# A change to a kernel

A Trainium2 kernel in raw Bass. Each change is traced through the code before it is run; then its result is given, and at the end why.

## The inputs

From the reference program:

~~~python
D_MODEL = 1024
BATCH = 1
SEQ = 512
DEPTH = 2
CTX_LEN = 256
GRID_W = 64
EPS = 1e-6
A_WIDTH = D_MODEL // 4
A_HEADS = 4
A_HEAD_DIM = A_WIDTH // A_HEADS
CHUNK = 128
B_WIDTH = D_MODEL // 2
B_HEADS = 4
B_V_DIM = B_WIDTH // B_HEADS
B_QK_DIM = B_V_DIM // 2
ROPE_AXIS_DIM = B_QK_DIM // 2
ROPE_THETA = 10000.0
Q_BLOCK = 128
C_WIDTH = D_MODEL // 4
C_CONV = 31
MIX_WIDTH = A_WIDTH + B_WIDTH + C_WIDTH
QK_COLS = B_HEADS * 2 * B_QK_DIM
COL_A = 0
COL_Q = COL_A + 2 * A_WIDTH
COL_K = COL_Q + QK_COLS
COL_V = COL_K + QK_COLS
COL_C = COL_V + B_WIDTH
IN_COLS = COL_C + 2 * C_WIDTH
D_FF = ((8 * D_MODEL // 3 + 127) // 128) * 128
FFN_CONV = 3
F32 = jnp.float32
HEAD_DIM = 64
A_HEADS_2 = 8
A_KV_HEADS = 2
A_GROUP = A_HEADS_2 // A_KV_HEADS
B_HEADS_2 = 8
NA_ROWS = 8
NA_COLS = 16
MLA_HEADS = 16
MLA_Q_LORA = 768
MLA_KV_LORA = 256
MLA_NOPE_DIM = 64
MLA_ROPE_DIM = 32
MLA_V_DIM = 64
D_FF_2 = 2816
CONV_WIDTH = 3
N_MOD = 6
DEEPNORM_ALPHA = (2 * DEPTH) ** 0.25
def setup_inputs(seed=0):
    out = dict(first_inputs(seed))
    for name, value in second_inputs(seed + 1).items():
        if name != "x":
            out[name + "_2"] = value
    return out
def setup_inputs(seed=0):
    import zlib
    import numpy as np
    out = dict(_drawn_inputs(seed))
    spreads = {}
    factors = {'ln_v_g': 3.447,
     'ln_v_b': 7.989,
     'b_s': 7.976,
     'q_norm_g': 6.572,
     'k_norm_g': 6.123,
     'subln_g': 2.703,
     'conv_b': 8.0,
     'ln_c_g': 4.355,
     'ln_c_b': 8.0,
     'ffn_conv_b': 5.193,
     'ctx_2': 8.0,
     'c_ctx_2': 4.069,
     'l0_q_gain_2': 8.0,
     'l0_k_gain_2': 8.0,
     'l0_rpb_2': 6.536,
     'l0_ln1_b_2': 2.817,
     'l0_conv_b_2': 8.0,
     'l0_ln2_b_2': 2.819,
     'l1_cq_gain_2': 8.0,
     'l1_ckv_gain_2': 8.0,
     'l1_w_uq_2': 5.805,
     'l1_ln1_b_2': 2.945,
     'l1_conv_b_2': 36.073,
     'l1_ln2_b_2': 2.876}
    for name, (base, spread) in spreads.items():
        noise = np.random.default_rng([zlib.crc32(name.encode()), seed]).standard_normal(out[name].shape)
        drawn = base * np.exp(spread * noise) if base else spread * noise
        out[name] = __import__('jax').numpy.asarray(drawn.astype(out[name].dtype))
    for name, factor in factors.items():
        out[name] = (out[name] * factor).astype(out[name].dtype)
    return out
~~~

## The kernel

This version passes the check below. Parts that the changes do not touch are left out, as marked.

~~~python
import math
from contextlib import ExitStack, contextmanager
import numpy as np
import concourse.bass as bass
from concourse import mybir
ALU = mybir.AluOpType
ACT = mybir.ActivationFunctionType
AX = mybir.AxisListType
F32 = mybir.dt.float32
F32R = mybir.dt.float32r
P = 128
D = 1024
DC = D // P
LAT, CTX = 512, 256
TOK = LAT + CTX
NTC = TOK // P
GRID_W = 64
EPS = 1e-6
FFC = 22
HFF = FFC // 2
# ... lines 21 to 25 left out
MASKED = -1e30
MODG = 6
# ... lines 28 to 44 left out
    row, col = (pos // GRID_W).astype(np.float32), (pos % GRID_W).astype(np.float32)
# ... lines 46 to 60 left out
    def __init__(self, name, w, kc, cols, toks, k0=0, m=P, regular=False):
        self.name, self.w, self.kc, self.cols, self.toks, self.k0, self.m = name, w, kc, cols, toks, k0, m
        self.regular = regular
        self.n = len(cols)
        self.t0 = None
def spans(toks):
    return [(0, LAT), (LAT, CTX)] if toks == TOK else [(0, toks)]
def build(nc, d, out):
    lin = []
    def add(*a, **k):
        x = Linear(*a, **k)
        x.t0 = sum(y.n for y in lin)
        lin.append(x)
        return x
    layers = []
    for blk in range(2):
        for l in range(2):
# ... lines 78 to 105 left out
            for half in range(2):
                up = []
                f0 = half * HFF
                up = add("up", (gate, val, f0), DC, list(range(2 * HFF)), [T] * (2 * HFF), regular=True)
                dn = add("down", down, HFF, [m * P for m in range(DC)], [T] * DC, k0=f0, regular=True)
# ... lines 111 to 115 left out
    ctx = ExitStack()
    with ctx:
        base = nc.sbuf_base
        arena = ctx.enter_context(nc.sbuf_tensor("arena", [P, (nc.sbuf_usable_end - base - 64) // 4], F32))
        at = [(base + 31) // 32 * 32]
        def place(name, shape, dt=F32, offset=None):
            nbytes = 4 * int(np.prod(shape[1:]))
            if offset is None:
                offset = at[0]
                at[0] += (nbytes + 31) // 32 * 32
            return nc.alloc_sbuf_tensor_at(name, shape, dt, offset=offset)
# ... lines 127 to 132 stand in the diff
        BIG = place("BIG", [P, 22 * TOK])
        big = lambda c: BIG[:, c * TOK:(c + 1) * TOK]
        MH = place("MH", [P, HFF, TOK], F32R, big0)
        ML = place("ML", [P, HFF, TOK], F32R, big0 + HFF * TOK * 4)
# ... lines 137 to 143 left out
        pt0 = at[0]
        PT = place("PT", [P, NTC, LAT])
        vt0 = at[0]
        VT = place("VT", [P, NTC, 512])
        TMP = [place(f"TMP{i}", [P, TOK]) for i in range(3)]
        CST = place("CST", [P, CONST_COLS])
        ONES = place("ONES", [P, P])
# ... lines 151 to 163 stand in the diff
        YP = place("YP", [P, 2, YPW], F32, vt0)
        VTA = place("VTA", [P, NTC, 256], F32, pt0 + LAT * 8)
# ... lines 166 to 171 left out
        MW = [place(f"MW{i}", [P, DC, 1024], F32, big0 + i * 32768) for i in range(2)]
# ... lines 173 to 187 left out
        PS = [bank(f"PS{i}") for i in range(4)]
        LIN = PS[0:2]
        STAT, AUX = PS[2], PS[3]
        biasd = nc.dram_tensor("bias_rows", (64, 120 * 64), F32, kind="Internal").ap()
        def sem(name):
            return ctx.enter_context(nc.semaphore(name))
        class S:
            hi_ready = sem("hi_ready")
# ... lines 196 to 203 stand in the diff
            rope_landed = sem("rope_landed")
            swap_landed = sem("swap_landed")
            bias_filled = sem("bias_filled")
            bias_made = sem("bias_made")
            pe_step = sem("pe_step")
            act_step = sem("act_step")
# ... lines 210 to 221 stand in the diff
            std_ready = sem("std_ready")
            rs_free = sem("rs_free")
# ... lines 224 to 255 left out
            rope_free = sem("rope_free")
# ... lines 257 to 275 left out
            eps_ready = sem("eps_ready")
            silu_in = sem("silu_in")
# ... lines 278 to 283 stand in the diff
            return not isinstance(value, int) or value > 0
        class Walk:
# ... lines 286 to 290 left out
            def value(self, counts, sem):
                v = counts.get(sem, 0)
                if self.i is not None and self.per.get(sem):
                    v = self.i * self.per[sem] + v
                return v
            def seen(self, sem, n=1, lag=0):
                self.taken[sem] = self.taken.get(sem, 0) + n
                return self.value(self.taken, sem) - lag if self.taken[sem] > lag else 0
            def one(self, sem, at=None):
                if at is None:
                    self.made[sem] = self.made.get(sem, 0) + 1
                    at = self.value(self.made, sem)
                self.last = (sem, at)
                return 1
# ... lines 305 to 321 left out
        PARAMS = {}
        for li, L in enumerate(layers):
            l, rows = L["l"], []
            if L["blk"] == 0:
                v = lambda n: d[n][l]
                rows = [("b", v("b_mod"), 48), ("g1", v("norm1_g"), 8), ("g2", v("norm2_g"), 8), ("vg", v("ln_v_g"), 2),
# ... lines 328 to 334 stand in the diff
                rows = [("b", v("b_ada"), 48), ("n1g", v("ln1_g"), 8), ("n1b", v("ln1_b"), 8), ("n2g", v("ln2_g"), 8),
                        ("n2b", v("ln2_b"), 8), ("fb", v("conv_b"), 22)]
                if l == 0:
# ... lines 338 to 346 stand in the diff
                for n, ap, k in rr:
                    place_of[n] = (part, r)
# ... lines 349 to 352 left out
            PARAMS[li] = (place_of, loads)
        def par(li, n, c=0, parts=slice(0, P)):
            part, r = PARAMS[li][0][n]
# ... lines 356 to 361 stand in the diff
            return t[:, bass.ds(c, 1), sl].rearrange("p a n -> p (a n)")
        def tiles(w, x, body, per, tail=None):
            n = x.n
            trips = (n - 2) // 2
            if x.regular and trips > 1 and (n % 2 == 0):
                with w.loop(trips, per) as i:
                    if callable(tail):
                        w.last = tail(i * 2 + x.t0)
                    elif tail is not None:
                        w.last = (tail, w.value(w.made, tail))
                    for s in range(2):
                        body(i * 2 + s, i * 2 + (x.t0 + s), s)
                if callable(tail):
                    w.last = tail(x.t0 + 2 * trips)
                rest = range(2 * trips, n)
            else:
                rest = range(n)
            for j in rest:
                body(j, x.t0 + j, j % 2)
        @block.sync
        def _(sp):
            w = Walk(sp)
            def load(x, j, t, s):
                slot = (x.t0 + s) % 2
                if positive(t - 1):
                    sp.wait_ge(S.lo_ready, t - 1)
                if x.name == "up":
                    gate, val, f0 = x.w
                    src, c0 = (gate, val)[s % 2]
                    f = (j - s) // 2 if isinstance(j, int) else None
                    c = c0 + (f0 + f) * P if f is not None else None
                else:
                    src = x.w
                    c = x.cols[j] if isinstance(j, int) else j * P
                k0 = x.k0 * P
                rows = src[k0:k0 + x.kc * P, :].rearrange("(k p) m -> p k m", p=P)
# ... lines 398 to 404 stand in the diff
                        slot = (x.t0 + s) % 2
                        sp.wait_ge(S.lo_ready, i * 2 + (x.t0 + s - 1))
                        src, c0 = (gate, val)[s]
# ... lines 408 to 420 stand in the diff
            sp.wait_ge(S.out_landed, 16 * (LAT // P))
        @block.gpsimd
        def _(pool):
# ... lines 424 to 462 stand in the diff
                            pool.dma_start(BST[64 * e:64 * e + 64, c, :], d["b_s"][l, 2 * c + e].partition_broadcast(64))\
                                .then_inc(S.bst_landed, 16)
                    for h in range(4):
                        if h or l:
                            pool.wait_ge(S.ws_turned, w.seen(S.ws_turned))
# ... lines 468 to 493 stand in the diff
                    for h in range(8):
                        if h >= 2:
                            pool.wait_ge(S.bias_free, w.seen(S.bias_free, 4))
                        for half in range(2):
# ... lines 498 to 535 left out
        def _(pe):
# ... lines 537 to 539 left out
            def mm(o, a, b, start, stop):
                return pe.matmul(o, a, b, start=start, stop=stop)
            def tile(t, s, kc, m, toks, hi, lo):
# ... lines 543 to 547 left out
                for a, n in spans(toks):
                    o = LIN[slot][0:m, a:a + n]
                    for k in range(kc):
                        mm(o, SPH[slot][:, k, 0:m], hi[:, k, a:a + n], k == 0, False)
# ... lines 552 to 573 stand in the diff
                        pe.wait_ge(S.mean_in, w.seen(S.mean_in))
                        for a, n in spans(toks):
                            for k, c in enumerate(grp):
                                last = mm(AUX[:, a:a + n], ONES[:], chunk(c)[:, a:a + n], k == 0, k == len(grp) - 1)
                        last.then_inc(S.mean_done, w.one(S.mean_done))
                    for k, c in enumerate(grp):
                        if k == 0:
                            if before := w.seen(S.std_ready, 1, 1):
                                pe.wait_ge(S.std_ready, before)
# ... lines 583 to 608 left out
            def softmax_units(todo, before_unit=None, with_unit=None):
# ... lines 610 to 650 left out
                pe.wait_ge(S.o_free, w.taken[S.o_free])
# ... lines 652 to 686 stand in the diff
                    linear(L["w_in"], HH, HL)
                if blk == 0:
                    pe.wait_ge(S.tile_free, L["w_in"].t0 + 20)
# ... lines 690 to 693 left out
                    for h in range(4):
                        pe.wait_ge(S.ws_landed, 16 * (4 * l + h + 1))
                        if before := w.seen(S.ws_copied, 1, 1):
                            pe.wait_ge(S.ws_copied, before)
                        if h == 0:
                            turns_read()
                        pe.transpose(AUX[:, 0:P], WSN[:], IDENT).then_inc(S.ws_turned, w.one(S.ws_turned))
# ... lines 701 to 720 left out
                    pe.wait_ge(S.tile_free, L["w_in"].t0 + 18)
# ... lines 722 to 731 left out
                    pe.wait_ge(S.tile_free, L["w_in"].t0 + 9)
# ... lines 733 to 790 left out
                pe.wait_ge(S.tile_free, L["w_out"].t0 + 8)
                norm([range(DC)], T, blk == 1, lambda c: X[:, c, :])
                for half in range(2):
# ... lines 794 to 802 stand in the diff
            pe.wait_ge(S.final_x, w.seen(S.final_x))
            for j in range(LAT // P):
                if before := w.seen(S.out_copied, 1, 2):
                    pe.wait_ge(S.out_copied, before)
                ps = (STAT, AUX)[j % 2]
# ... lines 808 to 811 left out
        def _(act):
# ... lines 813 to 835 left out
            def linear(x, evac, per=None, tail=None):
                def body(j, t, s):
                    looped = None if isinstance(t, int) else (w.i, x.t0 + s)
                    split_next(t, x.t0 + s, x, looped)
                    evac(j, t, x.t0 + s)
                tiles(w, x, body, per or {}, tail or (lambda t: (S.hi_ready, t + 1)))
            def norm(groups, toks, chunk, dim, center=False):
                for grp in groups:
                    for c in grp:
                        if center:
                            act.wait_ge(S.centered, w.seen(S.centered))
                        if before := w.seen(S.sq_used, 1, 2):
                            act.wait_ge(S.sq_used, before)
                        slot = (w.taken[S.sq_used] - 1) % 2
                        act.wait_ge(*w.last)
                        act.activation(TMP[slot][:, 0:toks], chunk(c)[:, 0:toks], ACT.Square)\
                            .then_inc(S.sq_ready, w.one(S.sq_ready))
                    act.wait_ge(S.sq_used, w.taken[S.sq_used])
                    if before := w.seen(S.rs_free, 1, 1):
                        act.wait_ge(S.rs_free, before)
                    act.wait_ge(*w.last)
                    act.activation(TMP[2][:, 0:toks], STAT[:, 0:toks], ACT.Sqrt, scale=1.0 / dim, bias=EPSB)\
                        .then_inc(S.std_ready, w.one(S.std_ready))
            def make_h():
                for c in range(DC):
                    act.wait_ge(S.h_mid, w.seen(S.h_mid))
                    act.wait_ge(*w.last)
                    act.activation(HH[:, c, 0:w.toks], TMP[c % 2][:, 0:w.toks], ACT.Copy)\
                        .then_inc(S.h_hi, w.one(S.h_hi))
# ... lines 865 to 876 left out
            def softmax_units(todo, with_unit=None):
# ... lines 878 to 906 left out
                for n in range(len(todo) + 2):
# ... lines 908 to 913 left out
                    if 2 <= n and todo[n - 2][1] == todo[n - 2][0]["nq"] // P - 1 and blk == 1:
                        G = todo[n - 2][0]
# ... lines 916 to 925 left out
            split(0, 0, kc_of[0], m_of[0])
# ... lines 927 to 953 stand in the diff
                if blk == 0:
                    def evac(j, t, s):
                        c, toks = L["order"][j], L["w_in"].toks[j]
                        act.wait_ge(S.tile_done, t + 1)
# ... lines 958 to 988 left out
                    norm([(c,) for c in range(4, 8)], T, big, P)
# ... lines 990 to 996 stand in the diff
                        act.wait_ge(*w.last)
# ... lines 998 to 1006 left out
                else:
                    def evac(j, t, s):
                        act.wait_ge(S.tile_done, t + 1)
# ... lines 1010 to 1102 left out
        def _(dve):
# ... lines 1104 to 1122 left out
            def linear(x, evac, per=None, tail=None):
                def body(j, t, s):
                    if not isinstance(t, int):
                        split(t + 1, (x.t0 + s + 1) % 2, x.kc, P)
                    elif t + 1 < n_tiles:
                        split(t + 1, (t + 1) % 2, kc_of[t + 1], m_of[t + 1])
                    evac(j, t, x.t0 + s)
                tiles(w, x, body, per or {}, tail)
            def norm(groups, toks, chunk, dim, apply, center=False):
                RS = TMP[2]
                for grp in groups:
                    if center:
                        dve.wait_ge(S.mean_done, w.seen(S.mean_done))
                        for c in grp:
                            dve.wait_ge(*w.last)
                            dve.scalar_tensor_tensor(out=chunk(c)[:, 0:toks], in0=AUX[:, 0:toks], scalar=-1.0 / dim, in1=chunk(c)[:, 0:toks], op0=ALU.mult, op1=ALU.add)\
                                .then_inc(S.centered, w.one(S.centered))
                    dve.wait_ge(S.std_ready, w.seen(S.std_ready))
                    dve.wait_ge(*w.last)
                    dve.reciprocal(RS[:, 0:toks], RS[:, 0:toks]).then_inc(S.dve_step, w.one(S.dve_step))
                    apply(grp, RS)
                    dve.wait_ge(*w.last)
                    dve.memset(SM[:, 15:16], 0.0).then_inc(S.rs_free, w.one(S.rs_free))
# ... lines 1146 to 1249 left out
                        dve.tensor_tensor(HL[G["rows"], G["dst"], cols], o, HH[G["rows"], G["dst"], cols].bitcast(F32), ALU.subtract)\
# ... lines 1251 to 1260 left out
            def residual(x, which, T):
                def evac(j, t, s):
                    dve.wait_ge(S.tile_done, t + 1)
                    sp = spans(T)
                    for n, (a, k) in enumerate(sp):
# ... lines 1266 to 1269 left out
                        done = S.tile_free if last else S.dve_step
                        dve.scalar_tensor_tensor(out=xc, in0=LIN[s % 2][:, a:a + k], scalar=g, in1=xc, op0=ALU.mult, op1=ALU.add)\
# ... lines 1272 to 1282 stand in the diff
                if blk == 0:
                    dve.wait_ge(*w.last)
                    dve.tensor_tensor(LAM[:, 0:1], par(li, "lq1"), par(li, "lk1"), ALU.mult)\
                        .then_inc(S.dve_step, w.one(S.dve_step))
# ... lines 1287 to 1291 left out
                    dve.tensor_tensor(LAM[:, 4:5], LAM[:, 3:4], LAM[:, 2:3], ALU.subtract)\
                        .then_inc(S.dve_step, w.one(S.dve_step))
                    dve.wait_ge(*w.last)
                    lam_init = 0.8 - 0.6 * math.exp(-0.3 * l)
# ... lines 1296 to 1306 stand in the diff
                    for n in range(2):
                        sc = MOD[:, n, 24 * k + 8:24 * k + 16]
                        done = S.mod_ready if k == n == 1 else S.dve_step
                        if blk == 0:
                            pt, r = PARAMS[li][0][("g1", "g2")[k]]
                            dve.wait_ge(*w.last)
                            dve.scalar_tensor_tensor(out=MUL[:, k, n, :], in0=sc, scalar=1.0, in1=PCOL[:, pt, r:r + 8], op0=ALU.add, op1=ALU.mult)\
                                .then_inc(done, w.one(done))
                        else:
                            dve.wait_ge(*w.last)
                            dve.tensor_scalar(MUL[:, k, n, :], sc, 1.0, None, ALU.add).then_inc(done, w.one(done))
                dve.wait_ge(*w.last)
                def A(k):
# ... lines 1320 to 1326 stand in the diff
                        dve.wait_ge(S.in_copied, 8)
                    make_h(TOK, None, 0, A(0), B(0))
                if blk == 0:
                    taps = [(k, c) for c in range(2) for k in range(CONV) ]
# ... lines 1331 to 1336 stand in the diff
                            c = j - 2
                            dve.wait_ge(S.sig_done, w.seen(S.sig_done))
                            dve.wait_ge(*w.last)
                            sp = spans(T)
                            for n, (a, k) in enumerate(sp):
                                o = PAD + a + (PAD if n else 0)
                                dve.wait_ge(*w.last)
                                dve.tensor_tensor(YP[:, c, o:o + k], big(16 + c)[:, a:a + k], big(18 + c)[:, a:a + k], ALU.mult)\
                                    .then_inc(S.dve_step, w.one(S.dve_step))
# ... lines 1346 to 1359 left out
                    linear(L["w_in"], lambda j, t, s: conv_steps(j))
# ... lines 1361 to 1382 left out
                    dve.wait_ge(S.tile_free, L["w_in"].t0 + 20)
# ... lines 1384 to 1516 left out
                dve.wait_ge(S.tile_free, L["w_out"].t0 + 8)
# ... lines 1518 to 1539 left out
                for half in range(2):
                    up, dn = L["ffn"][half]
                    f0 = half * HFF
                    def gate_or_val(j, t, s):
# ... lines 1544 to 1546 left out
                        if (s - up.t0) % 2 == 0:
# ... lines 1548 to 1562 left out
                            dve.memset(SM[:, 14:15], 0.0).then_inc(S.tile_free, w.one(S.tile_free, t + 1))
                        else:
# ... lines 1565 to 1569 left out
                            dve.memset(SM[:, 14:15], 0.0).then_inc(S.tile_free, w.one(S.tile_free, t + 1))
                            dve.wait_ge(S.ffn_hi, w.seen(S.ffn_hi))
                            dve.wait_ge(*w.last)
                            dve.tensor_tensor(chunk_ap(ML, f, slice(0, T)), TMP[1][:, 0:T], chunk_ap(MH, f, slice(0, T)).bitcast(F32), ALU.subtract)\
                                .then_inc(S.ffn_lo, w.one(S.ffn_lo))
                    linear(up, gate_or_val, {S.ffn_conv: 1, S.ffn_silu: 1, S.ffn_mid: 1, S.ffn_hi: 1, S.ffn_lo: 1,
# ... lines 1576 to 1581 stand in the diff
                    dve.wait_ge(*w.last)
                    dve.memset(SM[:, 8:9], 0.0).then_inc(S.x_done, w.one(S.x_done))
                    norm([range(DC)], T, lambda c: X[:, c, :], D, postnorm("n2g", "n2b"), True)
            dve.wait_ge(*w.last)
            dve.memset(SM[:, 8:9], 0.0).then_inc(S.final_x, w.one(S.final_x))
            for j in range(LAT // P):
                dve.wait_ge(S.out_turned, w.seen(S.out_turned))
                dve.wait_ge(*w.last)
                dve.tensor_copy(BIG[:, j * D:(j + 1) * D], (STAT, AUX)[j % 2][:, :]).then_inc(S.out_copied, w.one(S.out_copied))
# ... lines 1591 to 1610 left out
~~~

## The check

Each version is built for the chip and then run in the instruction-level simulator with its race detector on. The run must end, and the outputs must be finite and agree with the reference within bounds. A version can fail by a data race, a semaphore race, a deadlock, NaN or inf, wrong values, a read of memory that it has not written, or a refusal by the build. The simulator fills memory that was never written with NaN and refuses most reads of bytes that still belong to an earlier tile.

## Change 1, to the kernel above

~~~diff
--- before.py
+++ after.py
@@ -127,6 +127,7 @@
         def bank(name):
             return ctx.enter_context(nc.psum_tensor(name, [P, 1024], F32))
         X = place("X", [P, DC, TOK])
+        hh0 = at[0]
         HH = place("HH", [P, DC, TOK], F32R)
         HL = place("HL", [P, DC, TOK], F32R)
         big0 = at[0]
@@ -151,13 +152,17 @@
         PCOL = place("PCOL", [P, 2, P])
         MOD = place("MOD", [P, 2, 48])
         MUL = place("MUL", [P, 2, 2, DC])
-        SC = place("SC", [P, DC, 2])
+        MODN = place("MODN", [P, 96])
+        SC = place("SC", [P, DC, 4])
         LAM = place("LAM", [P, 8])
         SM = place("SM", [P, 16])
         assert at[0] <= nc.sbuf_usable_end, (at[0], nc.sbuf_usable_end)
         IDENT, BONES = CST[:, 0:128], CST[:, 128:256]
         ROT32 = CST[64:96, 256:288]
-        PSTG = place("PSTG", [P, P], F32, pt0 + 10240)
+        XSTG = nc.alloc_sbuf_tensor_at("XSTG", [P, NTC * D], F32, offset=hh0)
+        MS = [place(f"MS{i}", [P, DC, P], F32, pt0 + i * 4096) for i in range(2)]
+        MASK = place("MASK", [P, 30 * 64], F32, vt0)
+        PSTG = [place(f"PSTG{i}", [P, P], F32, pt0 + 10240 + 1024 * i) for i in range(2)]
         ROT = place("ROT", [P, P], F32, pt0 + 10752)
         COS = place("COS", [P, LAT], F32, pt0)
         SIN = place("SIN", [P, LAT], F32, pt0 + LAT * 4)
@@ -196,8 +201,6 @@
             lo_ready = sem("lo_ready")
             tile_done = sem("tile_done")
             tile_free = sem("tile_free")
-            x_landed = sem("x_landed")
-            param_landed = sem("param_landed")
             const_landed = sem("const_landed")
             ws_landed = sem("ws_landed")
             bst_landed = sem("bst_landed")
@@ -210,12 +213,12 @@
             dve_step = sem("dve_step")
             pool_step = sem("pool_step")
             ones_ready = sem("ones_ready")
-            in_turned = sem("in_turned")
             in_copied = sem("in_copied")
             par_turned = sem("par_turned")
             par_copied = sem("par_copied")
             c_ready = sem("c_ready")
-            mod_group = sem("mod_group")
+            mod_done = sem("mod_done")
+            mod_copied = sem("mod_copied")
             mod_ready = sem("mod_ready")
             sq_ready = sem("sq_ready")
             sq_used = sem("sq_used")
@@ -278,6 +281,9 @@
             final_x = sem("final_x")
             slab_landed = [sem("slab_landed0"), sem("slab_landed1")]
             mod_landed = [sem("mod_landed0"), sem("mod_landed1")]
+            param_landed = [sem("param_landed0"), sem("param_landed1")]
+            x_landed = [sem("x_landed"), sem("ctx_landed")]
+            ms_landed = [sem("ms_landed0"), sem("ms_landed1")]
             bias_landed = [sem("bias_landed0"), sem("bias_landed1")]
         block = ctx.enter_context(nc.Block())
         def positive(value):
@@ -328,7 +334,6 @@
                         ("vb", v("ln_v_b"), 2), ("cb", v("conv_b"), 2), ("cg", v("ln_c_g"), 2), ("cbb", v("ln_c_b"), 2),
                         ("fb", v("ffn_conv_b"), 22), ("sub", v("subln_g"), 1), ("qg", v("q_norm_g"), -2), ("kg", v("k_norm_g"), -2),
                         ("lq1", v("lam_q1"), -1), ("lk1", v("lam_k1"), -1), ("lq2", v("lam_q2"), -1), ("lk2", v("lam_k2"), -1)]
-                cc, cx = d["c"][0], d["c_ctx"]
                 second = [("fw", d["ffn_conv_w"][l].rearrange("k f -> (k f)"), 66), ("cw", d["conv_w"][l].rearrange("k f -> (k f)"), 62)]
             else:
                 v = lambda n: d[f"l{l}_{n}_2"]
@@ -338,9 +343,7 @@
                     rows += [("qg", v("q_gain"), -2), ("kg", v("k_gain"), -2)]
                 else:
                     rows += [("cqg", v("cq_gain"), 6), ("ckg", v("ckv_gain"), 2)]
-                cc, cx = d["c_2"][0], d["c_ctx_2"]
                 second = [("fw", v("conv_w").rearrange("k f -> (k f)"), 66)]
-            rows += [("c", cc, 8), ("cx", cx, 8)]
             place_of, loads = {}, []
             for part, rr in enumerate((rows, second)):
                 r, todo = 0, []
@@ -356,6 +359,16 @@
             if isinstance(c, int):
                 return PCOL[parts, part, r + c:r + c + 1]
             return PCOL[parts, part, bass.ds(c + r, 1)]
+        COND = (32, [(8 * n, ap, 8) for n, ap in enumerate((d["c"][0], d["c_ctx"], d["c_2"][0], d["c_ctx_2"]))])
+        ROW_TILES = [COND] + [tile_ for li in range(len(layers)) for tile_ in PARAMS[li][1]]
+        def rows_landed(n):
+            return 16 * sum(2 if cnt < 0 else 1 for _, todo in ROW_TILES[n % 2:n + 1:2] for _, _, cnt in todo)
+        def next_mod(li, half, name, j):
+            if li == len(layers) - 1:
+                return None
+            if name == "up":
+                return j + 24 * half
+            return 24 * half + 16 + j if isinstance(j, int) and j >= DC - 2 else None
         def chunk_ap(t, c, sl=slice(None)):
             if isinstance(c, int):
                 return t[:, c, sl]
@@ -398,7 +411,21 @@
                 m = m_of[x.t0 + j] if isinstance(j, int) else P
                 cols = slice(c, c + m) if isinstance(c, int) else bass.ds(c, m)
                 sp.dma_start(RAW[slot][:, 0:x.kc, 0:m], rows[:, :, cols]).then_inc(S.slab_landed[slot], 16)
-            def load_up_loop(x):
+                if isinstance(t, int) and t == 1:
+                    for g in range(MODG):
+                        if g >= 2:
+                            sp.wait_ge(S.mod_done, g - 1)
+                        sp.dma_start(MW[g % 2][:], layers[0]["w_ada"].rearrange("(k p) m -> p k m", p=P)[:, :, g * 1024:(g + 1) * 1024])\
+                            .then_inc(S.mod_landed[g % 2], 16)
+            def load_mod(li, half, name, j, s):
+                m = next_mod(li, half, name, j)
+                if m is None:
+                    return
+                sp.wait_ge(S.mod_done, m + (MODG + 48 * li - 1))
+                src = layers[li + 1]["w_ada"].rearrange("(k p) m -> p k m", p=P)
+                cols = slice(m * P, m * P + P) if isinstance(m, int) else bass.ds(m * P, P)
+                sp.dma_start(MS[s][:], src[:, :, cols]).then_inc(S.ms_landed[s], 16)
+            def load_up_loop(x, li, half):
                 gate, val, f0 = x.w
                 with w.loop((x.n - 2) // 2, {}) as i:
                     for s in range(2):
@@ -408,13 +435,23 @@
                         rows = src.rearrange("(k p) m -> p k m", p=P)
                         sp.dma_start(RAW[slot][:, 0:x.kc, :], rows[:, :, bass.ds(i * P + (c0 + f0 * P), P)])\
                             .then_inc(S.slab_landed[slot], 16)
+                        load_mod(li, half, "up", i * 2 + s, s)
                 for j in range(x.n - 2, x.n):
                     load(x, j, x.t0 + j, j % 2)
-            for x in lin:
-                if x.name == "up":
-                    load_up_loop(x)
-                else:
+                    load_mod(li, half, "up", j, j % 2)
+            for li, L in enumerate(layers):
+                first = lin.index(L["w_in"])
+                ffn0 = lin.index(L["ffn"][0][0])
+                for x in lin[first:ffn0]:
                     tiles(w, x, lambda j, t, s, x=x: load(x, j, t, s), {})
+                sp.wait_ge(S.tile_done, L["w_out"].t0 + 1)
+                for half in range(2):
+                    up, dn = L["ffn"][half]
+                    load_up_loop(up, li, half)
+                    def load_down(j, t, s):
+                        load(dn, j, t, s)
+                        load_mod(li, half, "down", j, s)
+                    tiles(w, dn, load_down, {})
             for j in range(LAT // P):
                 sp.wait_ge(S.out_copied, w.seen(S.out_copied))
                 sp.dma_start(out[0, j * P:(j + 1) * P, :], BIG[:, j * D:(j + 1) * D]).then_inc(S.out_landed, 16)
@@ -424,39 +461,44 @@
             w = Walk(pool)
             pool.memset(ONES[:], 1.0).then_inc(S.ones_ready, w.one(S.ones_ready))
             pool.dma_start(CST[:], d["shape_consts"]).then_inc(S.const_landed, 16)
-            def stage_tokens(src, n):
+            def stage_tokens(src, n, j0):
                 v = src.rearrange("(j p) c -> p j c", p=P)
-                pool.dma_start(BIG[:, 0:n * D].rearrange("p (j c) -> p j c", j=n), v).then_inc(S.x_landed, 16)
-            def load_params(li):
-                for r, todo in PARAMS[li][1]:
-                    if li or todo is not PARAMS[0][1][0][1]:
-                        pool.wait_ge(S.par_turned, w.seen(S.par_turned))
-                    for row, ap, cnt in todo:
-                        if cnt < 0:
-                            pool.dma_start(PSTG[row:row + 1, 0:64], ap.rearrange("(a n) -> a n", a=1)).then_inc(S.param_landed, 16)
-                            pool.dma_start(PSTG[row:row + 1, 64:128], ap.rearrange("(a n) -> a n", a=1)).then_inc(S.param_landed, 16)
-                        else:
-                            pool.dma_start(PSTG[row:row + cnt, :], ap.rearrange("(r n) -> r n", n=P)).then_inc(S.param_landed, 16)
+                pool.dma_start(XSTG[:, j0 * D:(j0 + n) * D].rearrange("p (j c) -> p j c", j=n), v).then_inc(S.x_landed[j0 > 0], 16)
+            def load_rows(n):
+                if n >= 2:
+                    pool.wait_ge(S.par_turned, n - 1)
+                stage = PSTG[n % 2]
+                for row, ap, cnt in ROW_TILES[n][1]:
+                    if cnt < 0:
+                        pool.dma_start(stage[row:row + 1, 0:64], ap.rearrange("(a n) -> a n", a=1)).then_inc(S.param_landed[n % 2], 16)
+                        pool.dma_start(stage[row:row + 1, 64:128], ap.rearrange("(a n) -> a n", a=1)).then_inc(S.param_landed[n % 2], 16)
+                    else:
+                        pool.dma_start(stage[row:row + cnt, :], ap.rearrange("(r n) -> r n", n=P)).then_inc(S.param_landed[n % 2], 16)
+            load_rows(0)
+            stage_tokens(d["x"][0], LAT // P, 0)
+            stage_tokens(d["ctx"][0], CTX // P, LAT // P)
+            load_rows(1)
+            pool.memset(MASK[:], MASKED).then_inc(S.pool_step, w.one(S.pool_step))
+            pool.wait_ge(*w.last)
+            for half in range(2):
+                pool.dma_start(biasd.rearrange("c (a n) -> (c a) n", a=2)[:, half * 30 * 64:(half + 1) * 30 * 64], MASK[:])\
+                    .then_inc(S.bias_filled, 16)
+            load_rows(2)
             for li, L in enumerate(layers):
                 blk, l = L["blk"], L["l"]
                 if li:
+                    pool.wait_ge(S.rope_free, w.seen(S.rope_free))
+                    load_rows(2 * li + 1)
+                    load_rows(2 * li + 2)
+                    if blk == 1 and l == 0:
+                        up = layers[li - 1]["ffn"][1][0]
+                        pool.wait_ge(S.tile_done, up.t0 + up.n)
+                        stage_tokens(d["ctx_2"][0], CTX // P, LAT // P)
                     dn = layers[li - 1]["ffn"][1][1]
+                    pool.wait_ge(S.mod_done, MODG + 48 * li)
                     pool.wait_ge(S.tile_done, dn.t0 + dn.n)
-                if li == 0:
-                    stage_tokens(d["x"][0], LAT // P)
-                    pool.wait_ge(S.in_turned, w.seen(S.in_turned))
-                    stage_tokens(d["ctx"][0], CTX // P)
-                elif blk == 1 and l == 0:
-                    stage_tokens(d["ctx_2"][0], CTX // P)
-                load_params(li)
-                if li == 0 or (blk == 1 and l == 0):
-                    pool.wait_ge(S.in_turned, w.seen(S.in_turned))
-                for g in range(MODG):
-                    if g >= 2:
-                        pool.wait_ge(S.mod_group, w.seen(S.mod_group))
-                    pool.dma_start(MW[g % 2][:], L["w_ada"].rearrange("(k p) m -> p k m", p=P)[:, :, g * 1024:(g + 1) * 1024])\
-                        .then_inc(S.mod_landed[g % 2], 16)
-                pool.wait_ge(S.mod_group, w.seen(S.mod_group, 2))
+                else:
+                    pool.wait_ge(S.mod_done, MODG)
                 if blk == 0:
                     for c in range(2):
                         for e in range(2):
@@ -468,26 +510,21 @@
                         pool.dma_start(WSN[:], d["w_s"][l, h]).then_inc(S.ws_landed, 16)
                     if l:
                         pool.wait_ge(S.ws_turned, w.seen(S.ws_turned))
-                elif l == 0:
-                    pool.memset(BIG[:, 0:60 * 64], MASKED).then_inc(S.pool_step, w.one(S.pool_step))
-                    pool.wait_ge(*w.last)
-                    pool.dma_start(biasd.rearrange("c (a n) -> (c a) n", a=2), BIG[:, 0:60 * 64]).then_inc(S.bias_filled, 16)
-                    pool.wait_ge(S.bias_filled, 16)
-                    rpb = d["l0_rpb_2"].rearrange("h r c -> (h r) c")
-                    flat = biasd.rearrange("c (r k) -> c r k", k=64)
-                    for c in range(64):
-                        start = min(max(c - 8, 0), 48)
-                        pool.dma_start(flat[c, :, start:start + 16], rpb[:, start - c + 15:start - c + 31]).then_inc(S.bias_made, 16)
-                    pool.wait_ge(S.bias_made, 16 * 64)
-                if li:
-                    pool.wait_ge(S.rope_free, w.seen(S.rope_free))
                 if not (blk == 1 and l == 1):
                     for n, dst in enumerate((COS, SIN)):
                         pool.dma_start(dst[:], d["ropes"][blk, n]).then_inc(S.rope_landed, 16)
                     pool.dma_start(ROT[:], d["rotations"][blk]).then_inc(S.rope_landed, 16)
                 else:
                     pool.dma_start(RTB[:], d["ropes"][2].rearrange("n p t -> p n t")).then_inc(S.rope_landed, 16)
+                if li == 0:
+                    pool.wait_ge(S.bias_filled, 32)
+                    rpb = d["l0_rpb_2"].rearrange("h r c -> (h r) c")
+                    flat = biasd.rearrange("c (r k) -> c r k", k=64)
+                    for c in range(64):
+                        start = min(max(c - 8, 0), 48)
+                        pool.dma_start(flat[c, :, start:start + 16], rpb[:, start - c + 15:start - c + 31]).then_inc(S.bias_made, 16)
                 if blk == 1 and l == 0:
+                    pool.wait_ge(S.bias_made, 16 * 64)
                     pool.wait_ge(S.kv_in, w.seen(S.kv_in))
                     pool.dma_start(KSW[0:64, :], big(4)[64:128, :]).then_inc(S.swap_landed, 16)
                     pool.dma_start(KSW[64:128, :], big(4)[0:64, :]).then_inc(S.swap_landed, 16)
@@ -552,22 +589,36 @@
                         mm(o, SPH[slot][:, k, 0:m], lo[:, k, a:a + n], False, False)
                         last = mm(o, SPL[slot][:, k, 0:m], hi[:, k, a:a + n], False, k == kc - 1)
                 last.then_inc(S.tile_done, 1)
-            def linear(x, hi, lo):
+            def linear(x, hi, lo, also=None):
                 def body(j, t, s):
                     jj = j if isinstance(j, int) else 0
                     tile(t, x.t0 + s, x.kc, m_of[x.t0 + jj], x.toks[jj], hi, lo)
+                    if also:
+                        also(j, s)
                 tiles(w, x, body, {})
-            def turn_tokens(n, first):
-                pe.wait_ge(S.x_landed, 16 * first)
-                for j in range(n):
+            def mod_with(li, half, name):
+                c0 = 2 * layers[min(li + 1, 3)]["blk"]
+                def also(j, s):
+                    m = next_mod(li, half, name, j)
+                    if m is None:
+                        return
+                    n = m // 2 if isinstance(m, int) else w.i + 12 * half
+                    pe.wait_ge(S.ms_landed[s], n * 16 + 16 * (24 * li + 1))
+                    o = STAT[:, 2 * m:2 * m + 2] if isinstance(m, int) else STAT[:, bass.ds(m * 2, 2)]
+                    for k in range(DC):
+                        last = mm(o, MS[s][:, k, :], SC[:, k, c0:c0 + 2], k == 0, k == DC - 1)
+                    last.then_inc(S.mod_done, 1)
+                return also
+            def turn_tokens(j0, n, first):
+                pe.wait_ge(S.x_landed[j0 > 0], 16 * first)
+                for j in range(j0, j0 + n):
                     if before := w.seen(S.in_copied, 1, 2):
                         pe.wait_ge(S.in_copied, before)
                     ps = (STAT, AUX)[j % 2]
                     for c in range(DC):
-                        last = pe.transpose(ps[:, c * P:(c + 1) * P], BIG[:, j * D + c * P:j * D + (c + 1) * P], IDENT)
+                        last = pe.transpose(ps[:, c * P:(c + 1) * P], XSTG[:, j * D + c * P:j * D + (c + 1) * P], IDENT)
                     last.then_inc(S.in_turned_tile, w.one(S.in_turned_tile))
                 pe.wait_ge(S.in_copied, w.taken[S.in_copied])
-                pe.transpose(AUX[:, 0:P], BIG[:, 0:P], IDENT).then_inc(S.in_turned, w.one(S.in_turned))
             def norm(groups, toks, center, chunk, full=True):
                 for grp in groups:
                     if center:
@@ -652,35 +703,38 @@
                 pe.wait_ge(S.pt_ready, w.taken[S.pt_ready])
             pe.wait_ge(S.const_landed, 16)
             pe.wait_ge(S.ones_ready, 1)
-            params_seen = 0
-            batches_in = 0
+            def turn_rows(n):
+                rows = ROW_TILES[n][0]
+                pe.wait_ge(S.param_landed[n % 2], rows_landed(n))
+                if n:
+                    pe.wait_ge(S.par_copied, n)
+                pe.transpose(AUX[:, 512:512 + rows], PSTG[n % 2][0:rows, :], IDENT[0:rows, 0:rows]).then_inc(S.par_turned, w.one(S.par_turned))
+            turn_rows(0)
             for li, L in enumerate(layers):
                 blk, l, T = L["blk"], L["l"], L["T"]
-                if l == 0:
-                    if blk == 0:
-                        batches_in += 1
-                        turn_tokens(LAT // P, batches_in)
-                    batches_in += 1
-                    turn_tokens(CTX // P, batches_in)
-                for part, (rows, todo) in enumerate(PARAMS[li][1]):
-                    params_seen += sum(2 if cnt < 0 else 1 for _, _, cnt in todo)
-                    pe.wait_ge(S.param_landed, 16 * params_seen)
-                    if before := w.seen(S.par_copied, 1, 1):
-                        pe.wait_ge(S.par_copied, before)
-                    pe.transpose(AUX[:, 512:512 + rows], PSTG[0:rows, :], IDENT[0:rows, 0:rows]).then_inc(S.par_turned, w.one(S.par_turned))
+                if li == 0:
+                    pe.wait_ge(S.par_copied, 1)
+                    turn_tokens(0, LAT // P, 1)
+                    turn_tokens(LAT // P, CTX // P, 1)
+                    norm([range(DC)], TOK, False, lambda c: X[:, c, :])
+                elif l == 0:
+                    turn_tokens(LAT // P, CTX // P, 2)
+                for part in range(2):
+                    turn_rows(2 * li + 1 + part)
                 if blk == 0:
                     pe.wait_ge(S.lam_in, w.seen(S.lam_in))
                     mm(AUX[:, 0:2], ONES[0:64, :], LAM[0:64, 0:2], True, True).then_inc(S.lam_done, w.one(S.lam_done))
-                pe.wait_ge(S.c_ready, w.seen(S.c_ready))
-                for g in range(MODG):
-                    pe.wait_ge(S.mod_landed[g % 2], 16 * (li * MODG // 2 + g // 2 + 1))
-                    for mt in range(8):
-                        o = STAT[:, 2 * (8 * g + mt):2 * (8 * g + mt) + 2]
-                        for k in range(DC):
-                            last = mm(o, MW[g % 2][:, k, mt * P:(mt + 1) * P], SC[:, k, :], k == 0, k == DC - 1)
-                    last.then_inc(S.mod_group, w.one(S.mod_group))
-                pe.wait_ge(S.mod_ready, w.seen(S.mod_ready))
-                if blk == 0:
+                if li == 0:
+                    pe.wait_ge(S.c_ready, 1)
+                    for g in range(MODG):
+                        pe.wait_ge(S.mod_landed[g % 2], 16 * (g // 2 + 1))
+                        for mt in range(8):
+                            o = STAT[:, 2 * (8 * g + mt):2 * (8 * g + mt) + 2]
+                            for k in range(DC):
+                                last = mm(o, MW[g % 2][:, k, mt * P:(mt + 1) * P], SC[:, k, 0:2], k == 0, k == DC - 1)
+                        last.then_inc(S.mod_done, w.one(S.mod_done))
+                    pe.wait_ge(S.mod_ready, w.seen(S.mod_ready))
+                elif blk == 0:
                     norm([range(DC)], TOK, False, lambda c: X[:, c, :])
                 pe.wait_ge(S.h_ready, w.seen(S.h_ready, DC))
                 if not (blk == 1 and l == 1):
@@ -794,9 +848,11 @@
                     if half == 0:
                         pe.wait_ge(S.h_ready, w.seen(S.h_ready, DC))
                     up, dn = L["ffn"][half]
-                    linear(up, HH, HL)
+                    linear(up, HH, HL, mod_with(li, half, "up"))
                     pe.wait_ge(S.ffn_lo, w.seen(S.ffn_lo, HFF))
-                    linear(dn, MH, ML)
+                    linear(dn, MH, ML, mod_with(li, half, "down"))
+                if li < 3:
+                    pe.wait_ge(S.mod_copied, li + 1)
                 pe.wait_ge(S.tile_free, L["ffn"][1][1].t0 + 8)
                 if blk == 1:
                     norm([range(DC)], T, True, lambda c: X[:, c, :])
@@ -927,27 +983,26 @@
             w.last = (S.hi_ready, 1)
             for li, L in enumerate(layers):
                 blk, l, T = L["blk"], L["l"], L["T"]
+                if li == 0:
+                    act.wait_ge(S.par_copied, 1)
+                    act.wait_ge(*w.last)
+                    act.activation(SC[:, :, :].rearrange("p c n -> p n c"), PCOL[:, 1, 0:32].rearrange("p (n c) -> p n c", c=DC), ACT.Silu)\
+                        .then_inc(S.c_ready, w.one(S.c_ready))
                 if l == 0:
-                    for j in ([*range(4), 4, 5] if blk == 0 else [4, 5]):
+                    for j in range(0 if blk == 0 else LAT // P, NTC):
                         act.wait_ge(S.in_turned_tile, w.seen(S.in_turned_tile))
                         ps = (STAT, AUX)[j % 2]
                         act.wait_ge(*w.last)
                         act.activation(X[:, :, j * P:(j + 1) * P], ps[:, :].rearrange("p (c n) -> p c n", n=P), ACT.Copy)\
                             .then_inc(S.in_copied, w.one(S.in_copied))
                     act.wait_ge(*w.last)
-                act.wait_ge(S.par_copied, w.seen(S.par_copied, 2))
-                for n, name in enumerate(("c", "cx")):
-                    part, r = PARAMS[li][0][name]
-                    done = S.c_ready if n else S.act_step
-                    act.wait_ge(*w.last)
-                    act.activation(SC[:, :, n:n + 1].rearrange("p c n -> p (c n)"), PCOL[:, part, r:r + 8], ACT.Silu)\
-                        .then_inc(done, w.one(done))
+                if li == 0:
+                    norm([range(DC)], TOK, lambda c: X[:, c, :], D)
                 if blk == 0:
                     act.wait_ge(S.lam_done, w.seen(S.lam_done))
                     act.wait_ge(*w.last)
                     act.activation(LAM[:, 2:4], AUX[:, 0:2], ACT.Exp).then_inc(S.lam_exp, w.one(S.lam_exp))
-                if blk == 0:
-                    act.wait_ge(S.mod_ready, w.seen(S.mod_ready))
+                if blk == 0 and l:
                     norm([range(DC)], TOK, lambda c: X[:, c, :], D)
                 w.toks = TOK
                 make_h()
@@ -990,7 +1045,6 @@
                     for c in range(4):
                         mix(2 + c, big(4 + c), T)
                 elif l == 0:
-                    act.wait_ge(S.bias_filled, 16)
                     def evac(j, t, s):
                         c = L["order"][j]
                         act.wait_ge(S.tile_done, t + 1)
@@ -1272,11 +1326,19 @@
                             .then_inc(done, w.one(done, t + 1 if last else None))
                 linear(x, evac, {S.dve_step: 2 * (len(spans(T)) - 1)}, lambda t: (S.tile_free, t))
             dve.memset(LAM[:], EPS).then_inc(S.eps_ready, w.one(S.eps_ready))
+            dve.wait_ge(S.par_turned, w.seen(S.par_turned))
+            dve.tensor_copy(PCOL[:, 1, 0:32], AUX[:, 512:544]).then_inc(S.par_copied, w.one(S.par_copied))
             split(0, 0, kc_of[0], m_of[0])
             for li, L in enumerate(layers):
                 blk, l, T = L["blk"], L["l"], L["T"]
+                if li == 0:
+                    dve.wait_ge(S.std_ready, w.seen(S.std_ready))
+                    dve.wait_ge(*w.last)
+                    dve.reciprocal(TMP[2][:, 0:TOK], TMP[2][:, 0:TOK]).then_inc(S.dve_step, w.one(S.dve_step))
                 for part, (rows, _) in enumerate(PARAMS[li][1]):
                     dve.wait_ge(S.par_turned, w.seen(S.par_turned))
+                    if li == 0 and part:
+                        dve.wait_ge(S.c_ready, 1)
                     dve.wait_ge(*w.last)
                     dve.tensor_copy(PCOL[:, part, 0:rows], AUX[:, 512:512 + rows]).then_inc(S.par_copied, w.one(S.par_copied))
                 dve.wait_ge(*w.last)
@@ -1296,11 +1358,13 @@
                     dve.wait_ge(*w.last)
                     dve.tensor_scalar(LAM[:, 5:6], LAM[:, 4:5], -lam_init, None, ALU.add)\
                         .then_inc(S.dve_step, w.one(S.dve_step))
-                dve.wait_ge(S.mod_group, w.seen(S.mod_group, MODG))
+                if li == 0:
+                    dve.wait_ge(S.mod_done, MODG)
+                raw = MODN if li else STAT
                 part, r = PARAMS[li][0]["b"]
                 for n in range(2):
                     dve.wait_ge(*w.last)
-                    dve.tensor_tensor(MOD[:, n, :], STAT[:, 0:96].rearrange("p (m v) -> p v m", v=2)[:, n, :], PCOL[:, part, r:r + 48], ALU.add)\
+                    dve.tensor_tensor(MOD[:, n, :], raw[:, 0:96].rearrange("p (m v) -> p v m", v=2)[:, n, :], PCOL[:, part, r:r + 48], ALU.add)\
                         .then_inc(S.dve_step, w.one(S.dve_step))
                 dve.wait_ge(*w.last)
                 for k in range(2):
@@ -1320,7 +1384,11 @@
                     return lambda n, c: MUL[:, k, n, c:c + 1]
                 def B(k):
                     return lambda n, c: MOD[:, n, 24 * k + c:24 * k + c + 1]
-                if blk == 0:
+                if li == 0:
+                    make_h(TOK, TMP[2], 0, A(0), B(0))
+                    dve.wait_ge(*w.last)
+                    dve.memset(SM[:, 15:16], 0.0).then_inc(S.rs_free, w.one(S.rs_free))
+                elif blk == 0:
                     norm([range(DC)], TOK, lambda c: X[:, c, :], D, lambda grp, RS: make_h(TOK, RS, 0, A(0), B(0)))
                 else:
                     if l == 0:
@@ -1331,6 +1399,7 @@
                     width = CONVW if l == 0 else LAT
                     def conv_steps(j):
                         if j == 0:
+                            dve.wait_ge(S.bias_filled, 32)
                             dve.wait_ge(*w.last)
                             dve.memset(YP[:], 0.0).then_inc(S.dve_step, w.one(S.dve_step))
                         if j in (2, 3):
@@ -1576,6 +1645,10 @@
                                                  S.dve_step: 2 * len(spans(T))}, S.ffn_lo)
                     residual(dn, 5, T)
                 dve.wait_ge(S.tile_free, L["ffn"][1][1].t0 + 8)
+                if li < 3:
+                    dve.wait_ge(S.mod_done, MODG + 48 * (li + 1))
+                    dve.wait_ge(*w.last)
+                    dve.tensor_copy(MODN[:], STAT[:, 0:96]).then_inc(S.mod_copied, w.one(S.mod_copied))
                 if blk == 1:
                     dve.wait_ge(*w.last)
                     dve.memset(SM[:, 8:9], 0.0).then_inc(S.mean_in, w.one(S.mean_in))
~~~

### Trace

1. The hunks, in order.
   - `hh0` marks the start of HH.
   - `MODN` (384 B) is new and `SC` grows to 4 columns. `XSTG` aliases HH, `MS[0..1]` take pt0..pt0+8192, `MASK` sits at vt0, and PSTG becomes two tiles at pt0+10240 and pt0+11264.
   - Semaphores: `mod_done` and `mod_copied` are new. `param_landed`, `x_landed` and `ms_landed` are pairs. `in_turned` and `mod_group` go.
   - `c`/`cx` rows move to a `COND` tile, with `ROW_TILES`, `rows_landed` and `next_mod` added.
   - SP loads MW at t==1, and MS slabs during the FFN.
   - Pool stages tokens, rows and mask early.
   - PE runs the next layer's modulation inside `up`/`down`, and the layer 0 norm moves ahead of the modulation.
   - ACT computes all of SC once. DVE copies STAT to MODN.

2. Space. The growth is 384+64 = 448 B; the rest are aliases. XSTG is 6·1024·4 = 24576 B, exactly HH (8·768·4). MASK is 7680 B inside VT's 12288. MW's 65536 fit in BIG's 67584. The total cannot be formed, because the slab buffers and CONST_COLS are left out.

3. Row tiles. Indices: COND is 0 and layer li owns 2li+1 and 2li+2. `rows_landed(2)` sums tiles 0 and 2, and `rows_landed(1)` sums tile 1. Before reloading a slot, `pool.wait_ge(S.par_turned, n - 1)` means tile n-2 has been transposed, and that transpose waited for its full landing. So one parity's semaphore never carries two tiles at once. The last tiles 7 and 8 wait for 6 and 7, both turned by the end of layer 2's turns. The count rule of two per negative entry matches the DMAs issued.

4. COND goes to `PCOL[:, 1, 0:32]`. Can layer 0 part 1 overwrite it before Silu reads it? DVE holds at `dve.wait_ge(S.c_ready, 1)`. SC column n is vector n, so blk 0 uses 0:2 and blk 1 uses 2:4 through `c0`. That agrees with the old per-block choice.

5. Startup cycle. SP loads tiles 0 and 1, then MW 0 and 1, and then waits for `mod_done` up to 4. PE needs only MW and c_ready to raise it, not slab 2. DVE copies COND and then splits tile 0; ACT splits tile 0 first and then waits for par_copied 1. No engine waits for something queued behind it.

6. Layer 0 STAT. The norm writes STAT, ACT's Sqrt reads it, and then the modulation writes STAT. PE waits for `c_ready`, which ACT raises before the norm, so that line does not order the read. Does another? `turn_rows(2)` waits for par_copied 2. DVE raises that only after `dve.wait_ge(S.std_ready, ...)` and its reciprocal. The Sqrt is therefore complete before the first modulation matmul.

7. TMP[2] holds the reciprocal through the modulation until `make_h(TOK, TMP[2], ...)`. The next Sqrt waits for rs_free, which is raised once there. Counts stay one per norm. TMP[0..1] had their last PE reads before std_ready.

8. XSTG against HH. In layer 0, make_h follows the modulation, which follows the transposes. For ctx_2, Pool waits for `tile_done` of layer 1's last `up`; `down` reads MH/ML, not HH. HH is next written after `dve.wait_ge(S.in_copied, 8)`: 6+2 = 8. x_landed[1] is waited at 16, then 32.

9. MS slabs. For `up`, j=0..21 gives m=0..21; `down` j=6,7 gives 22,23; half 1 gives 24..47. So 48 are made, parity m%2 = s. Loading m waits for 6+48li+m-1, the value after matmul m-2: for li=0, m=2 that is 7. PE waits for ms_landed[s] at 16·(24li+m//2+1): m=47, li=2 gives 16·72. In the loop `w.i + 12*half` equals m//2. SP has 10 trips plus two, as PE does. With the mod_done wait each slot has one load in flight.

10. MS overlaps PT, COS/SIN and VTA. `sp.wait_ge(S.tile_done, L["w_out"].t0 + 1)` puts the loads after the first w_out tile. The Trainium skill's TensorE page says matmuls start and complete in program order, so attention's PE reads are finished. The next layer's rope loads wait for `MODG + 48 * li`, after the last MS read.

11. STAT in the FFN. PE passes `h_ready` (DC), hence the earlier Sqrt, before modulation starts. Each group uses start at k==0. The skill's PSUM page says this clears bits of the bank and not its data, and groups run one after another, so finished columns stay. DVE copies at 6+48(li+1), and PE waits for `mod_copied` before reusing STAT. At li=3 `next_mod` returns None and both waits are skipped.

12. Removed `mod_ready` waits. ACT's layer 1 norm needs DVE's residual X: lam_done follows lam_in, which DVE raises after the residuals. PE's STAT use is held by mod_copied. ACT's removed `bias_filled` wait guarded BIG, which no longer stages the mask.

13. MASK. Two fills add 32; Pool waits for 32 before scattering into biasd, and waits for bias_made before kv_in. DVE waits for `bias_filled` 32 before clearing YP. Where BST and WSN lie is left out; nothing printed puts them on MASK or PSTG[1].

14. PSTG lies in PT's last chunk (10240..12288). For li ≥ 1 rows now load after `rope_free` alone, not after the previous layer's last tile. If that count rose before PT's last use, the row DMA would race with the softmax. Its increment is left out. The rope tables share PT's space, so a signal meaning those bytes may be rewritten would have to cover PT too. No printed line shows the contrary.

15. Operands. The PE writes PSUM with fp32 operands in SBUF; the runtime-offset output `bass.ds(m * 2, 2)` stays in one bank (columns 0..95). MASK is SBUF for GpSimd. MODN is written by DVE before its reader, chained by `w.last`.

16. Weighing: no printed line yields a fault. The riskiest access is the early row load into PT's bytes, closed by `pool.wait_ge(S.rope_free, ...)` only as far as its unseen increment covers PT. Next is STAT reuse in layer 0, closed through std_ready and par_copied. The forecast is a pass, with a data race as the main alternative.

Verdict before the run: it passes the check (chance of passing: 68 in 100).

### Result

The version passed the check.

## Why change 1 passed

A near version failed with a semaphore race:

~~~text
SemaphoreRace: PE (I-1352) waits for semaphore $105 param_landed >= 64, which can be met by Pool (I-1125) (incremented it to 16), Pool (I-1126) (incremented it to 32), Pool (I-1127) (incremented it to 48), Pool (I-1128) (incremented it to 64) and also by Pool (I-1149) (incremented it to 368), Pool (I-1150) (incremented it to 384), Pool (I-1151) (incremented it to 400), Pool (I-1152) (incremented it to 416): on hardware the wait may pass after either.
~~~

From that version to this one (the hunks that bear on the fault; 10 others are left out):

~~~diff
--- before.py
+++ after.py
@@ -202,6 +202,4 @@
             tile_done = sem("tile_done")
             tile_free = sem("tile_free")
-            x_landed = sem("x_landed")
-            param_landed = sem("param_landed")
             const_landed = sem("const_landed")
             ws_landed = sem("ws_landed")
@@ -285,4 +282,6 @@
             slab_landed = [sem("slab_landed0"), sem("slab_landed1")]
             mod_landed = [sem("mod_landed0"), sem("mod_landed1")]
+            param_landed = [sem("param_landed0"), sem("param_landed1")]
+            x_landed = [sem("x_landed"), sem("ctx_landed")]
             ms_landed = [sem("ms_landed0"), sem("ms_landed1")]
             bias_landed = [sem("bias_landed0"), sem("bias_landed1")]
@@ -364,5 +363,5 @@
         ROW_TILES = [COND] + [tile_ for li in range(len(layers)) for tile_ in PARAMS[li][1]]
         def rows_landed(n):
-            return 16 * sum(2 if cnt < 0 else 1 for _, todo in ROW_TILES[:n + 1] for _, _, cnt in todo)
+            return 16 * sum(2 if cnt < 0 else 1 for _, todo in ROW_TILES[n % 2:n + 1:2] for _, _, cnt in todo)
         def next_mod(li, half, name, j):
             if li == len(layers) - 1:
@@ -473,8 +471,8 @@
                 for row, ap, cnt in ROW_TILES[n][1]:
                     if cnt < 0:
-                        pool.dma_start(stage[row:row + 1, 0:64], ap.rearrange("(a n) -> a n", a=1)).then_inc(S.param_landed, 16)
-                        pool.dma_start(stage[row:row + 1, 64:128], ap.rearrange("(a n) -> a n", a=1)).then_inc(S.param_landed, 16)
+                        pool.dma_start(stage[row:row + 1, 0:64], ap.rearrange("(a n) -> a n", a=1)).then_inc(S.param_landed[n % 2], 16)
+                        pool.dma_start(stage[row:row + 1, 64:128], ap.rearrange("(a n) -> a n", a=1)).then_inc(S.param_landed[n % 2], 16)
                     else:
-                        pool.dma_start(stage[row:row + cnt, :], ap.rearrange("(r n) -> r n", n=P)).then_inc(S.param_landed, 16)
+                        pool.dma_start(stage[row:row + cnt, :], ap.rearrange("(r n) -> r n", n=P)).then_inc(S.param_landed[n % 2], 16)
             load_rows(0)
             stage_tokens(d["x"][0], LAT // P, 0)
@@ -708,5 +706,5 @@
             def turn_rows(n):
                 rows = ROW_TILES[n][0]
-                pe.wait_ge(S.param_landed, rows_landed(n))
+                pe.wait_ge(S.param_landed[n % 2], rows_landed(n))
                 if n:
                     pe.wait_ge(S.par_copied, n)
~~~

The near version broke at the staging of row tiles. `load_rows(0)` and `load_rows(1)` issue DMAs with no wait between them, because the wait stands under `if n >= 2`. Two tiles are then in flight.

In the near version both raised one `param_landed`. Tile 0 has four loads, so PE waits for 64. Tile 1 has ten single and six double entries, hence 22 DMAs and 352 more, reaching 416. The message names exactly these ends: I-1125 to I-1128 reach 64, and I-1149 to I-1152 reach 416. It says the wait "may pass after either", so PE could transpose `PSTG` rows that have not landed. The rule is in the message. The Trainium skill's DMA page agrees: two DMAs in flight on one semaphore can fill each other's count.

Here `S.param_landed[n % 2]` separates the neighbours, and `rows_landed` sums `ROW_TILES[n % 2:n + 1:2]`, giving 64 for tile 0 and 352 for tile 1. Tile n shares its semaphore only with tiles of its own parity, the latest of them tile n-2, and `pool.wait_ge(S.par_turned, n - 1)` issues it after that tile's transpose, which itself waited for the full count.

The kernel before the change also had a single `param_landed`. Its `par_turned` wait before every later tile kept one tile in flight.

The trace in hindsight. Step 3 decided it: it closes the very risk that the near version's run shows, with the right lines, though step 16 ranks the row load into PT's bytes as riskier.

Step 5 is false in "PE needs only MW and c_ready": in program order the token turns, the layer 0 norm, two row turns and `lam_in` come before the modulation. None of these needs slab 2, so its conclusion stands.

Step 14 is false in "after `rope_free` alone": `load_rows` also waits for `par_turned` at n-1, 2 for tile 3. That wait does not speak for PT.

Steps 13 and 14 rest on left-out lines, the places of BST and WSN and the increment of `rope_free`. The pass settles these for the simulator; a chip run is not run.

To carry over. When a change double-buffers DMA staging so that two tiles may be in flight, check, for each wait for a tile's full count, that every increment of its semaphore that the wait does not count is ordered after that wait or after the increments that it counts.
